# A change to a kernel

A Trainium2 kernel in raw Bass. Each change is traced through the code before it is run; then its result is given, and at the end why.

## The inputs

From the reference program:

~~~python
D_MODEL = 1024
BATCH = 1
SEQ = 512
DEPTH = 1
DEC_BATCH = 8
DEC_SEQ = 1
PAST_LEN = 256
PAGE_SIZE = 128
HEAD_DIM = 64
H_FOX = 8
H_NSA = 8
H_KV = 2
GQA_GROUP = H_NSA // H_KV
W_FOX = H_FOX * HEAD_DIM
W_NSA = H_NSA * HEAD_DIM
W_KV = H_KV * HEAD_DIM
D_FF = 2816
CMP_STRIDE = 16
CMP_LEN = 32
CMP_RATIO = CMP_LEN // CMP_STRIDE
CMP_HIDDEN = HEAD_DIM
SLC_LEN = 64
SLC_TOPN = 16
WINDOW = 512
ROPE_THETA = 10000.0
Q_BLOCK = 128
EPS = 1e-6
NEG = -1e30
FORCE_SCORE = 1e4
N_PAGES = PAST_LEN // PAGE_SIZE
N_POOL = (5 * DEC_BATCH * N_PAGES + 3) // 4
WIN_BUF = min(WINDOW, PAST_LEN)
IN_SPLITS = (W_FOX, W_FOX, W_FOX, H_FOX, W_NSA, 6 * W_KV, 3 * H_NSA)
IN_COLS = W_FOX * 3 + H_FOX + W_NSA + 6 * W_KV + 3 * H_NSA
kernel_name = 'hymba_fox_nsa_macaron_decode_step'
~~~

The reference program's inputs, by name, type and shape:

~~~text
x_prompt: float32 [1, 512, 1024]
x_sample: float32 [8, 1, 1024]
cache_fox_kv: float32 [1, 20, 128, 2, 8, 64]
cache_fox_logf: float32 [1, 20, 128, 8]
cache_nsa_kv: float32 [1, 20, 128, 4, 2, 64]
state_nsa_win_kv: float32 [1, 8, 256, 2, 2, 64]
page_table: int32 [8, 2]
g_ffn1_pre: float32 [1, 1024]
w_ffn1_gate: float32 [1, 1024, 2816]
w_ffn1_up: float32 [1, 1024, 2816]
w_ffn1_down: float32 [1, 2816, 1024]
g_ffn1_post: float32 [1, 1024]
g_mix_pre: float32 [1, 1024]
w_in: float32 [1, 1024, 2848]
b_fox_f: float32 [1, 8]
w_cmpk_1: float32 [1, 2048, 64]
w_cmpk_2: float32 [1, 64, 64]
pe_cmpk: float32 [1, 32, 64]
w_cmpv_1: float32 [1, 2048, 64]
w_cmpv_2: float32 [1, 64, 64]
pe_cmpv: float32 [1, 32, 64]
g_fox_out: float32 [1, 512]
g_nsa_out: float32 [1, 512]
w_out: float32 [1, 1024, 1024]
g_mix_post: float32 [1, 1024]
g_ffn2_pre: float32 [1, 1024]
w_ffn2_gate: float32 [1, 1024, 2816]
w_ffn2_up: float32 [1, 1024, 2816]
w_ffn2_down: float32 [1, 2816, 1024]
g_ffn2_post: float32 [1, 1024]
~~~

## The kernel

This version passes the check below. Parts that the changes do not touch are left out, as marked.

~~~python
from contextlib import ExitStack
import numpy as np
import concourse.bass as bass
from concourse import mybir
F32 = mybir.dt.float32
F32R = mybir.dt.float32r
BF16 = mybir.dt.bfloat16
I32 = mybir.dt.int32
ALU = mybir.AluOpType
ACT = mybir.ActivationFunctionType
AX = mybir.AxisListType
P = 128
D_MODEL, SEQ, DEC, PAST, PAGE = 1024, 512, 8, 256, 128
TOK = SEQ + DEC
HALF = TOK // 2
DH, HF, HN, HKV = 64, 8, 8, 2
D_FF = 2816
CMP_STRIDE, CMP_LEN = 16, 32
THETA, EPS, NEG = 10000.0, 1e-6, -1e30
KT = D_MODEL // P
FT = D_FF // P
QT = SEQ // P
SCALE = DH ** -0.5
GROUPS = (12, 10)
# ... lines 25 to 33 left out
ROWS = DEC * HF
WARM = (34, 28, 20)
HSQ_PE, HSS_AT = 4, 2
# ... lines 37 to 46 left out
N_SEG = X_PAGES * PAGE // CMP_STRIDE
# ... lines 48 to 52 left out
TILES = (["fg"] + ["fq"] * 4 + ["fk"] * 4 + ["fv"] * 4
         + ["nq"] * 4 + ["cmpk", "slck", "wink", "cmpv", "slcv", "winv"])
NPROJ = len(TILES)
ROPED = ("nq", "cmpk", "slck", "wink")
AUXED = ROPED + ("fg", "fv", "slcv", "winv")
STACKED = ("fq", "nq", "fk", "slck", "wink")
STORED = {5 + n: ("fox", n) for n in range(8)}
# ... lines 60 to 63 left out
GAINS = ["ffn1_pre", "ffn1_post", "mix_pre", "out", "mix_post", "ffn2_pre", "ffn2_post"]
FFN_ITEMS = 2 * FT + 2 * 2 * KT
IT_PROJ = FFN_ITEMS
IT_OUT = IT_PROJ + NPROJ
IT_F2 = IT_OUT + KT
N_ITEMS = IT_F2 + FFN_ITEMS
FFN_STEPS = FFN_ITEMS // 2
def const_columns():
    at, out = 0, {}
# ... lines 73 to 87 left out
        part = []
        for kind, g, size, _, gates in ffn_phases():
# ... lines 90 to 110 left out
    def __init__(self, phase, par, m=None, i=None):
        self.kind, self.g, self.size, before, gates = phase
        self.number, self.i, self.par = m, i, par
        self.m = m if i is None else i * 2 + (2 + par)
        self.M = self.m + before
        self.gate = self.m + gates
        self.offset = before + 2 + par
def run_ffn(eng, body):
    for phase in ffn_phases():
# ... lines 120 to 122 left out
        with eng.Fori(0, (size - 4) // 2) as i:
            for par in (0, 1):
                body(Step(phase, par, i=i))
        for m in (size - 2, size - 1):
            body(Step(phase, m % 2, m=m))
def layer_kernel(nc, I, O):
    with ExitStack() as ctx:
        made = {}
        def sem(name):
# ... lines 132 to 146 stand in the diff
        class Region:
            def __init__(self, start, size):
                self.at, self.end = start, start + size
            def put(self, name, shape, dt):
                here = self.at
                size = int(np.prod(shape[1:])) * (2 if dt == BF16 else 4)
                self.at += -(-size // 32) * 32
                assert self.at <= self.end, (name, self.at, self.end)
                return nc.alloc_sbuf_tensor_at(name, shape, dt, offset=here)
        cc, ncol = const_columns()
        kept = cc["causal"][0]
        tile_b = TOK * 4
        fixed = Region(base, 16384)
        C = fixed.put("consts", [P, kept], F32)
        gains = fixed.put("gains", [P, KT * len(GAINS) + 1], F32)
        R1 = fixed.put("token_rstd", [P, TOK], F32)
# ... lines 163 to 177 left out
        H = dense.put("H", [P, KT, TOK], F32)
        xh0 = dense.at
        XH = dense.put("XH", [P, KT, TOK], F32R)
        xl0 = dense.at
        XL = dense.put("XL", [P, KT, TOK], F32R)
        w_at = dense.at
        RAW = dense.put("RAW", [P, 2, 2, KT * P], F32)
        WH = dense.put("WH", [P, 2, KT * P], F32R)
        WL = dense.put("WL", [P, 2, KT * P], F32R)
        a0, asize = dense.end, base + room - dense.end
        ffn = Region(a0, asize)
        UH = ffn.put("UH", [P, GROUPS[0], TOK], F32R)
        UL = ffn.put("UL", [P, GROUPS[0], TOK], F32R)
        Y = ffn.put("Y", [P, KT, TOK], F32)
        GT = ffn.put("GT", [P, 2, TOK], F32)
        UT = ffn.put("UT", [P, 2, TOK], F32)
        ST = ffn.put("ST", [P, 2, TOK], F32)
# ... lines 195 to 200 stand in the diff
        KXN = att.put("KXN", [P, 4, SEQ], F32)
        VTN = att.put("VTN", [P, QT, 2 * P], F32)
        f0 = att.at
# ... lines 204 to 206 left out
        att.at = f0 + 24640
        p0 = att.at
        PTS = att.put("PTS", [P, PT_SLOTS, QT, P], F32)
        t0 = att.at
        TR = att.put("TR", [P, 4, TOK], F32)
        r0 = att.at
        PR = [att.put("PRB", [P, 4, SEQ], F32)]
        att.at = r0 + 4 * tile_b
        pa0 = att.at
# ... lines 216 to 229 left out
        rope = Region(r0, 4 * tile_b)
        RO = rope.put("RO", [P, 2, TOK], F32)
        RC = rope.put("RC", [P, TOK], F32)
        RS = rope.put("RS", [P, TOK], F32)
# ... lines 234 to 240 stand in the diff
        W1 = at("W1", [P, 2, SEGS, 2, DH], xh0 + HKV * X_PAGES * 2 * PAGE * 4)
        HG = at("HG", [P, 2, N_WIN - 1], xh0 + 8192)
        VF = [at("VF0", [P, 8, 512], xh0), at("VF1", [P, 8, 512], xh0 + 16384)]
        SCM = at("SCM", [P, QT, HN, 32], xh0)
        kf_b = -(-16 * NEWK // 32) * 32
        kf0 = xh0 + 66048 - 5 * kf_b
        KF = [at(f"KF{n}", [P, 4, NEWK], kf0 + kf_b * n if n < 5 else xh0 + 32768 + kf_b * (n - 5))
# ... lines 248 to 265 left out
        QBF = at("QBF", [P, 4, DEC * 32], f0)
        PCT = at("PCT", [P, 2, SEQ], f0 + 4096)
# ... lines 268 to 277 stand in the diff
        def const(name):
            a, b = cc[name]
            return C[:, a:b]
        ident, ones = const("ident"), const("ones")
        cos, sin = const("cos"), const("sin")
# ... lines 283 to 288 stand in the diff
            return ap.rearrange("p (a n) -> p a n", a=2)
        def row(t, n):
            if isinstance(n, int):
                return t[:, n, :]
            return t[:, bass.ds(n, 1), :].rearrange("p a n -> p (a n)")
        def view(ap, start, dims):
            return bass.AP(ap.tensor, ap.offset + start, [list(ap.ap[0])] + dims)
# ... lines 296 to 300 left out
        D_F = (0, len(dmas) - FFN_STEPS)
        IT_F = (0, IT_F2)
        def item_width(k):
            if IT_PROJ <= k < IT_F2:
                return KT * P
            M = (k if k < IT_PROJ else k - IT_F2) // 2
            for kind, g, size, before, _ in ffn_phases():
                if before <= M < before + size:
                    return (KT if kind == "gu" else GROUPS[g] // 2) * P
        w_raw = [sem("w_raw0"), sem("w_raw1")]
        w_hi, w_lo = sem("w_hi"), sem("w_lo")
        used = sem("items_used")
# ... lines 313 to 336 stand in the diff
                write(s.M * 2 + (IT_F[f] + 2 + e), (IT_F[f] + e) % 2, slot, count, j, width)
            return item, behind
# ... lines 339 to 349 left out
        POST = {"a": "ffn1_post", "b": "mix_post", "c": "ffn2_post"}
        def score_bank(v):
            return v % 4
        def scale_p(eng, tensor_scalar, u):
# ... lines 354 to 357 left out
            gate, times = (None, {}) if fox else (gates[:, i, c:c + 1], {"op1": ALU.mult})
# ... lines 359 to 373 left out
        def _(sp):
# ... lines 375 to 387 left out
            def stream_ffn(f, skip):
                for phase in ffn_phases():
                    kind, g, size, before, _ = phase
                    first = D_F[f] + before
# ... lines 392 to 394 left out
                    width = I["w_" + name].shape[-1]
# ... lines 396 to 403 left out
            sp.dma_start(gains[:, :], I["gains"]).then_inc(sem("gains_in"), 16)
            sp.dma_start(H[:, 0:2, :], I["x"][:, 0:2, :]).then_inc(sem("x_in0"), 16)
            stream(0, 1)
            for q in range(1, 4):
                sp.dma_start(H[:, 2 * q:2 * q + 2, :], I["x"][:, 2 * q:2 * q + 2, :]).then_inc(
# ... lines 409 to 412 left out
            sp.dma_start(O["win_old"], I["win_old"]).then_inc(sem("old_stored"), 16)
            stream_ffn(0, True)
# ... lines 415 to 421 stand in the diff
            page = [sp.value_load(pages[0:1, n:n + 1], min_val=0, max_val=N_POOL - 1) for n in range(NPAGE)]
            sp.wait_ge(used, IT_OUT)
            sp.wait_ge(w_hi, IT_OUT)
            sp.wait_ge(w_lo, IT_OUT)
            for n in (0, 1):
                for odd in (0, 1):
                    part = slice(64 * odd, 64 * odd + 64)
# ... lines 429 to 444 left out
            first = SEQ // PAGE
# ... lines 446 to 494 left out
            sp.wait_ge(sem("kf_scored"), 1)
            sp.dma_start(VW[:, :, :], I["win_v"]).then_inc(sem("vw_in"), 16)
# ... lines 497 to 503 stand in the diff
        def _(act):
            split, split_behind = splitter(act, "hi")
            def finished(s, t, par, number):
                if number is None or number >= 2:
                    act.wait_ge(sem("acc"), since("acc", s, t - 1))
                nc.scalar.activation(SQ[:, par, :], row(Y, t), ACT.Square).then_inc(sem("ysq"), 1)
                act.wait_ge(sem("ysq"), since("ysq", s, t + 1))
                g = KT * GAINS.index(POST[s])
                col = gains[:, bass.ds(t + g, 1)] if number is None else gains[:, t + g:t + g + 1]
                nc.scalar.activation(row(Y, t), row(Y, t), ACT.Copy, scale=col).then_inc(sem("yg"), 1)
            def rstd(s, kind, factor, dst, done):
                if s == "0":
                    nc.scalar.preload_act_table_set("natural_log_exp_and_others")
                act.wait_ge(sem(kind), since(kind, s, 1))
                e = 1 if factor == 4 else 0
                nc.scalar.activation(two(ST[:, 0, :]), halves(2), ACT.Ln, scale=factor / D_MODEL,
                                     bias=const("eps")[:, e:e + 1]).then_inc(sem(kind + "_ln"), 1)
                act.wait_ge(sem(kind + "_ln"), since(kind + "_ln", s, 1))
                nc.scalar.activation(dst, ST[:, 0, :], ACT.Exp, scale=-0.5).then_inc(sem(done), 1)
            def operands(s, name, arrived):
                for t in range(KT):
                    arrived(t)
                    nc.scalar.activation(XH[:, t, :], H[:, t, :], ACT.Copy, scale=gain(name, t)).then_inc(
# ... lines 527 to 545 stand in the diff
                        act.wait_ge(sem("evac"), since("evac", f, st.M * 2 + 1))
                        if st.number is None or st.gate >= 2:
                            act.wait_ge(sem("hid"), since("hid", f, st.gate - 1))
                        nc.scalar.activation(ST[:, st.par, :], GT[:, st.par, :], ACT.Silu).then_inc(
                            sem("silu"), 1)
                    split_behind(f, st, 1)
                    if st.kind == "gu":
                        act.wait_ge(sem("hid"), since("hid", f, st.gate + 1))
                        nc.scalar.copy(row(UH, st.m), HT[:, st.par, :]).then_inc(sem("hid_hi"), 1)
                    elif st.g == 1:
                        act.wait_ge(sem("evac"), since("evac", f, st.M * 2 + 2))
# ... lines 557 to 560 left out
            def arrived(t):
# ... lines 562 to 613 left out
            def softplus():
                act.wait_ge(sem("lf_abs"), 1)
                nc.scalar.activation(LF[2][32:40, :], LF[1][32:40, :], ACT.Exp, scale=-1.0).then_inc(
                    sem("lf_exp"), 1)
                act.wait_ge(sem("lf_exp"), 1)
                nc.scalar.activation(LF[3][32:40, :], LF[2][32:40, :], ACT.Ln,
                                     bias=ones[32:40, 0:1]).then_inc(sem("lf_ln"), 1)
            def forget_out():
                act.wait_ge(sem("lf_done"), 1)
                act.dma_start(O["logf"], LF[4][32:40, :]).then_inc(sem("lf_stored"), 16)
                act.wait_ge(sem("new_cleared"), 1)
# ... lines 625 to 631 stand in the diff
                    if kind != "fg" and kind not in ROPED:
                        stacks(j)
# ... lines 634 to 673 left out
                                     bias=const("eps")[:, 0:1]).then_inc(sem("oss_ln"), 1)
# ... lines 675 to 680 left out
                    sem("xhi"), 1)
# ... lines 682 to 758 left out
                output_log(g)
            for g in (0, 1):
# ... lines 761 to 774 stand in the diff
            chain = {}
            def link(ins, name="dve_chain"):
                chain[name] = chain.get(name, 0) + 1
                ins.then_inc(sem(name), 1)
                dve.wait_ge(sem(name), chain[name])
            def low(s, name, t):
                dve.wait_ge(sem("xhi"), since("xhi", s, t + 1))
                src = OT if s == "o" else H
                nc.vector.scalar_tensor_tensor(out=XL[:, t, :], in0=src[:, t, :], scalar=gain(name, t),
                                               in1=XH[:, t, :], op0=ALU.mult, op1=ALU.subtract).then_inc(
                    sem("xlo"), 1)
            def token_rstd(s):
                dve.wait_ge(sem("hsq"), since("hsq", s, KT))
                link(nc.vector.tensor_tensor(Y[:, 4:6, :], Y[:, 4:6, :], Y[:, 6:8, :], ALU.add))
# ... lines 789 to 817 stand in the diff
                        nc.vector.tensor_tensor(two(UT[:, st.par, :]), halves(1), two(R1[:, :]),
                                                ALU.mult).then_inc(sem("evac"), 1)
                        split_behind(f, st, 1)
                        dve.wait_ge(sem("silu"), since("silu", f, st.gate + 1))
                        dve.wait_ge(sem("evac"), since("evac", f, st.M * 2 + 2))
                        if st.number is None or st.gate >= 2:
                            dve.wait_ge(sem("hid_lo"), since("hid_lo", f, st.gate - 1))
                        nc.vector.tensor_tensor(HT[:, st.par, :], ST[:, st.par, :], UT[:, st.par, :],
# ... lines 826 to 831 stand in the diff
                    else:
                        nc.vector.tensor_tensor(two(row(Y, st.m)), two(row(Y, st.m)), halves(st.par),
                                                ALU.add).then_inc(sem("evac"), 2)
                    split_behind(f, st, 1)
                run_ffn(dve, body)
            split(0)
# ... lines 838 to 844 left out
            def rope_part(j):
# ... lines 846 to 853 left out
                before = [i for i in STORED if TILES[i] in ROPED and of_kind(i, ROPED) == r - 2]
# ... lines 855 to 902 left out
            def project():
                for j in range(NPROJ + 1):
                    if j < NPROJ:
                        dve.wait_ge(used, IT_PROJ + j + 1)
                        if j >= 4:
# ... lines 908 to 911 left out
                                dve.wait_ge(sem("stack_hi"), of_kind(old, STACKED) + 1)
                            if TILES[old] in AUXED:
# ... lines 914 to 924 stand in the diff
                        if TILES[j] not in ROPED:
                            stacks(j)
# ... lines 927 to 1119 left out
            dve.wait_ge(sem("lf_new"), 1)
            dve.wait_ge(sem("turned_out"), of_kind(NPROJ, ("fg", "fv", "slcv", "winv")))
            attention()
# ... lines 1123 to 1134 stand in the diff
        @block.gpsimd
        def _(pool):
            nc.gpsimd.memset(fg_new[:, :], 0.0)
            nc.gpsimd.memset(cumb[:, :], 0.0).then_inc(sem("new_cleared"), 1)
            def accumulate(s, t, par, number):
                if number == KT - 1:
                    return
                pool.wait_ge(sem("ysq"), since("ysq", s, t + 1))
                if number == 0:
                    nc.gpsimd.tensor_copy(ACC[:, :], SQ[:, 0, :]).then_inc(sem("acc"), 1)
                    return
                pool.wait_ge(sem("acc"), since("acc", s, t))
                nc.gpsimd.tensor_tensor(ACC[:, :], ACC[:, :], SQ[:, par, :], ALU.add).then_inc(
                    sem("acc"), 1)
            def ffn(f, s):
                def body(st):
                    if st.kind == "gu":
                        pool.wait_ge(sem("hid_hi"), since("hid_hi", f, st.gate + 1))
                        nc.gpsimd.tensor_tensor(row(UL, st.m), HT[:, st.par, :], row(UH, st.m),
                                                ALU.subtract).then_inc(sem("hid_lo"), 1)
# ... lines 1155 to 1161 left out
                        pool.wait_ge(sem("projected"), j + 1)
# ... lines 1163 to 1222 left out
        def _(pe):
            def ready(k):
                pe.wait_ge(w_hi, k + 1)
                pe.wait_ge(w_lo, k + 1)
            def products(par, n, xh, xl, slot, first=True, last=True, kt0=0, arrived=None):
                for kt in range(n):
                    if arrived:
                        arrived(kt)
                    cols = slice(kt * P, kt * P + P)
                    for p, (w, x) in enumerate(((WH, xh), (WH, xl), (WL, xh))):
                        for half in (0, 1):
                            q = nc.tensor.matmul(ps[:, 2 * slot + half, 0:HALF], w[:, par, cols],
                                                 x[:, kt0 + kt, half * HALF:(half + 1) * HALF],
                                                 start=first and kt == 0 and p == 0,
                                                 stop=last and kt == n - 1 and p == 2)
                q.then_inc(used, 1)
            def all_partitions(src, slot, start=True, stop=True):
                for half in (0, 1):
                    q = nc.tensor.matmul(ps[:, 2 * slot + half, 0:HALF], ones,
                                         src[:, half * HALF:(half + 1) * HALF], start=start, stop=stop)
                return q
            def keep_warm(count, bank=7):
                for _ in range(count):
                    nc.tensor.matmul(ps[:, bank, :], cumb[:, 0:P], cumb[:, :], start=True, stop=True)
            def first_operands(s, kt):
                if kt >= KT - HSQ_PE:
                    t = kt - (KT - HSQ_PE)
                    if t == 0 and s == "0":
                        pe.wait_ge(sem("consts_in"), 16)
                    pe.wait_ge(sem("hsq"), since("hsq", s, t + 1))
                    all_partitions(Y[:, t, :], 2, start=t == 0, stop=False)
                pe.wait_ge(sem("xlo"), since("xlo", s, kt + 1))
            def token_squares(s, kt):
# ... lines 1256 to 1270 stand in the diff
                        if not first:
                            pe.wait_ge(sem("evac"), since("evac", f, st.M * 2 - (2 if known == 0 else 1)))
                        products(IT_F[f] % 2, KT, XH, XL, 0,
                                 arrived=(lambda kt: first_operands(before, kt)) if first else None)
                        ready(k + 1)
                        if not first:
                            pe.wait_ge(sem("evac"), since("evac", f, st.M * 2))
                        products((IT_F[f] + 1) % 2, KT, XH, XL, 1,
                                 arrived=(lambda kt: token_squares(before, kt)) if first else None)
                        return
                    n = GROUPS[st.g] // 2
                    if known == 0:
                        pe.wait_ge(sem("evac"), since("evac", f, st.M * 2 - 1))
# ... lines 1284 to 1289 stand in the diff
                            arrived = lambda kt, e=e: pe.wait_ge(sem("hid_lo"), since("hid_lo", f, hidden + e * n + kt + 1))
                        ready(k + e)
# ... lines 1292 to 1302 stand in the diff
                    return
                src = TR[:, j % 4, :]
                pe.wait_ge(sem("projected"), j + 1)
                if kind in ROPED:
                    if of_kind(j, ROPED):
                        pe.wait_ge(sem("rope_sin"), of_kind(j, ROPED))
                    for half in (0, 1):
                        q = nc.tensor.matmul(ps[:, 6 + half, 0:HALF], const("rot"),
                                             src[:, half * HALF:(half + 1) * HALF], start=True, stop=True)
                    q.then_inc(sem("turned"), 1)
                    return
                n = of_kind(j, ("fg", "fv", "slcv", "winv"))
                if n:
                    pe.wait_ge(sem("turned_out"), n)
                if kind != "fg":
                    nc.tensor.transpose(ps[0:DEC, 5, 0:P], src[:, SEQ:TOK], ident)
                for i in range(QT):
# ... lines 1320 to 1333 stand in the diff
                W = P * (i + 1)
                if v >= 4:
                    pe.wait_ge(sem("att_exp"), v - 2)
                for j in (0, 1):
                    h, part = unit(v + j)[1], slice(64 * j, 64 * j + 64)
                    QX, KX, k = (QXF, KXF, h // 2) if fox else (QXN, KXN, 2 * br + h // 4)
                    nc.tensor.matmul(ps[:, score_bank(v + j), 0:W], QX[part, h // 2, i * P:i * P + P], KX[part, k, 0:W],
                                     start=True, stop=False, skip_group_check=True)
                for j in (0, 1):
                    h, bank = unit(v + j)[1], ps[:, score_bank(v + j), :]
# ... lines 1344 to 1569 left out
            pe.wait_ge(sem("projected"), NPROJ)
# ... lines 1571 to 1574 left out
            def by_groups(t):
                for g in (0, 1):
                    if t == 1:
                        pe.wait_ge(sem("oss_ln"), g + 1)
                    slot = 2 * (t % 2) + g
                    for kt in range(4 * g, 4 * g + 4):
                        if t == 0:
                            pe.wait_ge(sem("xlo"), since("xlo", "o", kt + 1))
                        cols = slice(kt * P, kt * P + P)
# ... lines 1584 to 1588 left out
                    if t == 0 and g == 0:
                        pe.wait_ge(sem("oacc"), 3)
                        pe.wait_ge(sem("o_new"), 2)
                        all_partitions(OACC[:, 0, :], 2).then_inc(sem("oss"), 1)
                        pe.wait_ge(sem("att_out"), 8)
                        pe.wait_ge(sem("oacc"), 5)
                        all_partitions(OACC[:, 1, :], 3, stop=False)
# ... lines 1596 to 1609 stand in the diff
    pos = np.concatenate([np.arange(SEQ), np.full(DEC, PAST)]).astype(np.float32)
    ang = np.tile(inv, P // (DH // 2))[:, None] * pos[None, :]
    rot = np.zeros((P, P), np.float32)
    for m in range(P):
        low = m % DH < DH // 2
        rot[m + (DH // 2 if low else -(DH // 2)), m] = -1.0 if low else 1.0
# ... lines 1616 to 1630 left out
        for part in range(3):
# ... lines 1632 to 1637 left out
        "eps": np.tile([EPS, 4 * EPS], (P, 1)),
# ... lines 1639 to 1643 left out
    def get(name):
        return np.asarray(x[name])
    def items(w):
        k, n = w.shape
        return w.reshape(k // P, P, n // P, P).transpose(2, 1, 0, 3)
# ... lines 1649 to 1651 left out
    cols = [get("g_" + n)[0].reshape(KT, P).T for n in ("ffn1_pre", "ffn1_post", "mix_pre")]
    cols.append(np.concatenate([get("g_fox_out")[0], get("g_nsa_out")[0]]).reshape(KT, P).T)
    cols += [get("g_" + n)[0].reshape(KT, P).T for n in ("mix_post", "ffn2_pre", "ffn2_post")]
    bias = np.zeros((P, 1), np.float32)
# ... lines 1656 to 1658 left out
        gu = np.stack([items(get(f"w_ffn{f}_gate")[0]), items(get(f"w_ffn{f}_up")[0])], axis=2)
# ... lines 1660 to 1674 left out
    tiles = [fg, w[:, 0:fox], w[:, nq:kv]] + [w[:, kv + P * n:kv + P * n + P] for n in order]
# ... lines 1676 to 1699 left out
OUTPUTS = {"y": (P, KT, TOK), "fox": (8, P, TOK), "logf": (HF, TOK), "nsa": (4, P, TOK), "win": (2, P, TOK),
           "win_old": (DEC * PAST, 2 * P)}
def kernel(**inputs):
# ... lines 1703 to 1706 left out
    I = {n: nc.dram_tensor(f"in_{n}", a.shape, mybir.dt.from_np(a.dtype), kind="ExternalInput").ap()
         for n, a in arrays.items()}
    O = {n: nc.dram_tensor(f"out_{n}", s, F32, kind="ExternalOutput").ap() for n, s in OUTPUTS.items()}
# ... lines 1710 to 1726 left out
~~~

## The check

Each version is built for the chip and then run in the instruction-level simulator with its race detector on. The run must end, and the outputs must be finite and agree with the reference within bounds. A version can fail by a data race, a semaphore race, a deadlock, NaN or inf, wrong values, a read of memory that it has not written, or a refusal by the build. The simulator fills memory that was never written with NaN and refuses most reads of bytes that still belong to an earlier tile.

## Change 1, to the kernel above

~~~diff
--- before.py
+++ after.py
@@ -132,15 +132,25 @@
             if name not in made:
                 made[name] = ctx.enter_context(nc.semaphore(name))
             return made[name]
-        signals = {"xhi": (KT, "0aob"), "xlo": (KT, "0aob"), "hsq": (KT, "0ab"), "hacc": (1, "0ab"),
-                   "hss": (1, "0ab"), "hss_ln": (1, "0ab"), "rstd": (1, "0ab"),
-                   "ysq": (KT, "abc"), "yg": (KT, "abc"), "normed": (KT, "abc"), "mixed": (KT, "abc"),
-                   "acc": (KT - 1, "abc"), "yss": (1, "abc"), "yss_ln": (1, "abc"), "yrstd": (1, "abc"),
-                   "evac": (2 * FFN_STEPS, (0, 1)), "silu": (FT, (0, 1)), "hid": (FT, (0, 1)),
-                   "hid_hi": (FT, (0, 1)), "hid_lo": (FT, (0, 1))}
+        two_halves = {"0": KT, "a": 2 * KT, "o": KT, "b": 2 * KT, "c": 2 * KT}
+        last_halved, once = dict.fromkeys("abc", KT + 1), {"0": 1, "a": 2, "b": 2, "c": 2}
+        ffns = {0: 1, 1: 1}
+        def stages(names, counts, times=1):
+            return {n: times * counts[n] for n in names}
+        signals = {"xhi": stages("0aob", two_halves), "xlo": stages("0aob", two_halves),
+                   "hsq": stages("0ab", two_halves), "hacc": stages("0ab", once), "hss": stages("0ab", once),
+                   "hss_ln": stages("0ab", once), "rstd": stages("0ab", once),
+                   "ysq": last_halved, "yg": last_halved, "normed": stages("abc", two_halves),
+                   "mixed": stages("abc", two_halves), "acc": dict.fromkeys("abc", KT - 1),
+                   "yss": stages("abc", once), "yss_ln": stages("abc", once), "yrstd": stages("abc", once),
+                   "evac": stages((0, 1), ffns, 2 * FFN_STEPS), "silu": stages((0, 1), ffns, FT),
+                   "hid": stages((0, 1), ffns, FT), "hid_hi": stages((0, 1), ffns, FT),
+                   "hid_lo": stages((0, 1), ffns, FT)}
         def since(name, stage, n):
-            each, stages = signals[name]
-            return n + each * stages.index(stage)
+            for s, each in signals[name].items():
+                if s == stage:
+                    return n
+                n += each
         base = 16640
         room = nc.sbuf_usable_end // 32 * 32 - base - 512
         ctx.enter_context(nc.sbuf_tensor("reserved", [P, room // 4], F32))
@@ -195,6 +205,9 @@
         HT = ffn.put("HT", [P, 2, TOK], F32)
         SQ = ffn.put("SQ", [P, 2, TOK], F32)
         ACC = ffn.put("ACC", [P, TOK], F32)
+        early = [(ffn.put(f"EH{n}", [P, KT * P], F32R), ffn.put(f"EL{n}", [P, KT * P], F32R)) for n in (0, 1)]
+        early.append(tuple(nc.alloc_sbuf_tensor_at(name, [P, KT * P], F32R, offset=o)
+                           for name, o in (("EH2", a0 + 10 * tile_b), ("EL2", a0 + 22 * tile_b))))
         att = Region(a0, asize)
         OT = att.put("OT", [P, 8, TOK], F32)
         QXN = att.put("QXN", [P, 4, SEQ], F32)
@@ -234,7 +247,7 @@
         fgr = Region(p0, 12288)
         LF = [fgr.put(f"LF{i}", [P, TOK], F32) for i in range(5)]
         cum_hi = fgr.put("cum_hi", [P, SEQ], BF16)
-        late = nc.alloc_sbuf_tensor_at("late", [P, P + HF * P], F32, offset=pa0)
+        late = nc.alloc_sbuf_tensor_at("late", [P, P + HF * P], F32, offset=a0)
         def at(name, shape, offset):
             return nc.alloc_sbuf_tensor_at(name, shape, F32, offset=offset)
         X = at("X", [P, HKV, X_PAGES, 2, PAGE], xh0)
@@ -268,10 +281,10 @@
         KW = at("KW", [P, DEC, NEWK], f0 + 8192)
         VS = at("VS", [P, NPAGE, P], f0 + 8192 + 4 * DEC * NEWK)
         KD = at("KD", [P, DEC, NEWK], t0)
-        on = Region(t0, 4 * tile_b)
-        OR = on.put("OR", [P, 2, TOK], F32)
+        on = Region(t0 + 2 * tile_b, 2 * tile_b)
+        OR = at("OR", [P, 2, TOK], a0 + 14 * tile_b)
         OACC = on.put("OACC", [P, 2, TOK], F32)
-        OU = at("OU", [P, 2, TOK], pa0)
+        OU = at("OU", [P, 2, TOK], a0 + 12 * tile_b)
         osq = Region(f0 + 8192, 3 * tile_b)
         OSQ = osq.put("OSQ", [P, 3, TOK], F32)
         ps = ctx.enter_context(nc.psum_tensor("ps", [P, 8, 512], F32))
@@ -283,6 +296,8 @@
         def gain(name, t):
             n = KT * GAINS.index(name) + t
             return gains[:, n:n + 1]
+        def columns(h):
+            return slice(h * HALF, (h + 1) * HALF)
         def halves(slot):
             return ps[:, 2 * slot:2 * slot + 2, 0:HALF]
         def two(ap):
@@ -313,24 +328,40 @@
         def raw_behind(f, s, e):
             d = D_F[f] + 1 + s.offset
             return d % 2, s.i * 16 + 16 * (d // 2 + 1), e
+        def border(k):
+            for first in (IT_PROJ, IT_F2):
+                if isinstance(k, int) and first <= k < first + 5:
+                    return k - first
+            return None
+        def weight_tiles(k, par):
+            if border(k) in (0, 1, 2):
+                return [t[:, :] for t in early[border(k)]]
+            return WH[:, par, :], WL[:, par, :]
         def splitter(eng, part):
             def write(k, par, slot, count, j, width):
-                if not isinstance(k, int) or k >= 2:
+                if border(k) is not None:
+                    eng.wait_ge(used, k - border(k) - (0, 0, 0, 0, 1)[border(k)] - (4 if border(k) < 3 else 0))
+                elif not isinstance(k, int) or k >= 2:
                     eng.wait_ge(used, k - 1)
+                hi, lo = weight_tiles(k, par)
                 if part == "hi":
                     eng.wait_ge(w_raw[slot], count)
-                    nc.scalar.copy(WH[:, par, 0:width], RAW[:, slot, j, 0:width]).then_inc(w_hi, 1)
+                    nc.scalar.copy(hi[:, 0:width], RAW[:, slot, j, 0:width]).then_inc(w_hi, 1)
                 else:
                     eng.wait_ge(w_hi, k + 1)
-                    nc.vector.tensor_tensor(WL[:, par, 0:width], RAW[:, slot, j, 0:width],
-                                            WH[:, par, 0:width], ALU.subtract).then_inc(w_lo, 1)
+                    nc.vector.tensor_tensor(lo[:, 0:width], RAW[:, slot, j, 0:width],
+                                            hi[:, 0:width], ALU.subtract).then_inc(w_lo, 1)
             def item(k):
                 if k < N_ITEMS:
                     d, j = where[k]
                     write(k, k % 2, d % 2, 16 * (d // 2 + 1), j, item_width(k))
             def behind(f, s, e):
+                if f == 1 and s.kind == "gu" and s.g == 0 and s.number == 0:
+                    return
                 if s.number is not None:
                     item(IT_F[f] + 2 * s.M + 2 + e)
+                    if f == 0 and s.M == FFN_STEPS - 1 and e == 1:
+                        item(IT_PROJ + 2)
                     return
                 slot, count, j = raw_behind(f, s, e)
                 width = (KT if s.kind == "gu" else GROUPS[s.g] // 2) * P
@@ -415,7 +446,7 @@
             n_in = (NPROJ + 1) // 2
             mid = FFN_STEPS
             stream(mid, 3)
-            sp.wait_ge(sem("rstd"), since("rstd", "a", 1))
+            sp.wait_ge(sem("rstd"), since("rstd", "a", 2))
             sp.dma_start(late[:, :], I["consts"][:, kept:ncol]).then_inc(sem("late_in"), 16)
             stream(mid + 3, n_in - 3)
             sp.wait_ge(sem("pages_in"), 16)
@@ -497,7 +528,11 @@
             sp.wait_ge(sem("d_ot"), 2)
             stream(mid + n_in, KT // 2)
             stream_ffn(1, False)
-            sp.wait_ge(sem("y_stored"), 16 * KT)
+            for h in (0, 1):
+                for t in range(KT):
+                    sp.wait_ge(sem("mixed"), since("mixed", "c", h * KT + t + 1))
+                    sp.dma_start(O["y"][:, t, columns(h)], H[:, t, columns(h)]).then_inc(sem("y_stored"), 16)
+            sp.wait_ge(sem("y_stored"), 16 * 2 * KT)
             sp.wait_ge(sem("lf_stored"), 16)
             sp.wait_ge(sem("old_stored"), 16)
         @block.scalar
@@ -527,19 +562,55 @@
                         sem("xhi"), 1)
                     nc.scalar.activation(Y[:, t, :], H[:, t, :], ACT.Square).then_inc(sem("hsq"), 1)
                 rstd(s, "hss", 1, R1[:, :], "rstd")
+            def half_rstd(s, h, kind, factor, dst, done):
+                act.wait_ge(sem(kind), since(kind, s, h + 1))
+                e = 1 if factor == 4 else 0
+                nc.scalar.activation(ST[:, 0, columns(h)], ps[:, 4 + h, 0:HALF], ACT.Ln, scale=factor / D_MODEL,
+                                     bias=const("eps")[:, e:e + 1]).then_inc(sem(kind + "_ln"), 1)
+                act.wait_ge(sem(kind + "_ln"), since(kind + "_ln", s, h + 1))
+                nc.scalar.activation(dst[:, columns(h)], ST[:, 0, columns(h)], ACT.Exp, scale=-0.5).then_inc(
+                    sem(done), 1)
+            def half_finished(s, h):
+                t = KT - 1
+                act.wait_ge(sem("last_out"), 2 * "abc".index(s) + h + 1)
+                if h == 0:
+                    act.wait_ge(sem("acc"), since("acc", s, t - 1))
+                nc.scalar.activation(SQ[:, t % 2, columns(h)], Y[:, t, columns(h)], ACT.Square).then_inc(sem("ysq"), 1)
+                act.wait_ge(sem("ysq"), since("ysq", s, KT + h))
+                g = KT * GAINS.index(POST[s]) + t
+                nc.scalar.activation(Y[:, t, columns(h)], Y[:, t, columns(h)], ACT.Copy,
+                                     scale=gains[:, g:g + 1]).then_inc(sem("yg"), 1)
             def after(s, name):
-                rstd(s, "yss", 4 if s in "ac" else 1, GT[:, 0, :], "yrstd")
+                factor = 4 if s in "ac" else 1
+                first = {"a": IT_PROJ, "b": IT_F2, "c": None}[s]
+                half_finished(s, 0)
+                half_rstd(s, 0, "yss", factor, GT[:, 0, :], "yrstd")
                 if name is None:
+                    half_finished(s, 1)
+                    half_rstd(s, 1, "yss", factor, GT[:, 0, :], "yrstd")
                     return
-                operands(s, name, lambda t: act.wait_ge(sem("mixed"), since("mixed", s, t + 1)))
+                for h in (0, 1):
+                    for t in range(KT):
+                        act.wait_ge(sem("mixed"), since("mixed", s, h * KT + t + 1))
+                        nc.scalar.activation(XH[:, t, columns(h)], H[:, t, columns(h)], ACT.Copy,
+                                             scale=gain(name, t)).then_inc(sem("xhi"), 1)
+                        nc.scalar.activation(Y[:, t, columns(h)], H[:, t, columns(h)], ACT.Square).then_inc(
+                            sem("hsq"), 1)
+                        if h == 0 and t == 1:
+                            half_finished(s, 1)
+                        elif h == 0 and t == 5:
+                            half_rstd(s, 1, "yss", factor, GT[:, 0, :], "yrstd")
+                        elif h == 1 and t == 3:
+                            split(first + 3)
+                        elif h == 1 and t == 5:
+                            half_rstd(s, 0, "hss", 1, R1[:, :], "rstd")
+                half_rstd(s, 1, "hss", 1, R1[:, :], "rstd")
             def ffn(f, s):
                 def body(st):
                     if st.kind == "down" and st.g == 1 and st.number == 0:
                         nc.scalar.preload_act_table_set("natural_log_exp_and_others")
                     split_behind(f, st, 0)
                     if st.kind == "down" and st.number == KT - 1 and st.g == 1:
-                        act.wait_ge(sem("evac"), since("evac", f, st.M * 2 + 2))
-                        finished(s, st.m, st.par, st.number)
                         split_behind(f, st, 1)
                         return
                     if st.kind == "gu":
@@ -625,7 +696,7 @@
                 nc.scalar.copy(fg_new[32:40, :], LF[4][32:40, SEQ:TOK]).then_inc(sem("lf_new"), 1)
             def project():
                 for j in range(NPROJ):
-                    if j + 2 < NPROJ:
+                    if 2 <= j < NPROJ - 2:
                         split(IT_PROJ + j + 2)
                     act.wait_ge(sem("projected"), j + 1)
                     kind = TILES[j]
@@ -761,14 +832,13 @@
                 output_rstd(g)
             for t in range(KT):
                 split(IT_OUT + t + 2)
-                act.wait_ge(sem("ydone_b"), t + 1)
-                finished("b", t, t % 2, t)
+                if t < KT - 1:
+                    act.wait_ge(sem("ydone_b"), t + 1)
+                    finished("b", t, t % 2, t)
+            split(IT_F2 + 2)
             after("b", "ffn2_pre")
             ffn(1, "c")
             after("c", None)
-            for t in range(KT):
-                act.wait_ge(sem("mixed"), since("mixed", "c", t + 1))
-                act.dma_start(O["y"][:, t, :], H[:, t, :]).then_inc(sem("y_stored"), 16)
         @block.vector
         def _(dve):
             split, split_behind = splitter(dve, "lo")
@@ -789,29 +859,58 @@
                 nc.vector.tensor_tensor(Y[:, 4, :], Y[:, 4, :], Y[:, 5, :], ALU.add).then_inc(
                     sem("hacc"), 1)
                 dve.wait_ge(sem("rstd"), since("rstd", s, 1))
+            def last_out(s, h):
+                t, c = KT - 1, columns(h)
+                if h == 0:
+                    dve.wait_ge(sem("half_done"), "abc".index(s) + 1)
+                else:
+                    dve.wait_ge(used, {"a": IT_PROJ, "b": IT_F2, "c": N_ITEMS}[s])
+                if s == "b":
+                    nc.vector.tensor_tensor(Y[:, t, c], ps[:, 4 + h, 0:HALF], OR[:, 0, c], ALU.mult)
+                    link(nc.vector.tensor_tensor(OU[:, t % 2, c], ps[:, 6 + h, 0:HALF], OR[:, 1, c], ALU.mult))
+                    q = nc.vector.tensor_tensor(Y[:, t, c], Y[:, t, c], OU[:, t % 2, c], ALU.add)
+                else:
+                    q = nc.vector.tensor_tensor(Y[:, t, c], Y[:, t, c], ps[:, 2 + h, 0:HALF], ALU.add)
+                q.then_inc(sem("last_out"), 1)
             def after(s, name):
-                dve.wait_ge(sem("yrstd"), since("yrstd", s, 1))
-                for t in range(KT + 2):
-                    if t < KT:
-                        dve.wait_ge(sem("yg"), since("yg", s, t + 1))
-                        if t >= 2:
-                            dve.wait_ge(sem("mixed"), since("mixed", s, t - 1))
-                        nc.vector.tensor_tensor(UT[:, t % 2, :], Y[:, t, :], GT[:, 0, :], ALU.mult).then_inc(
-                            sem("normed"), 1)
-                    if 1 <= t <= KT:
-                        dve.wait_ge(sem("normed"), since("normed", s, t))
-                        nc.vector.tensor_tensor(H[:, t - 1, :], H[:, t - 1, :], UT[:, (t - 1) % 2, :],
-                                                ALU.add).then_inc(sem("mixed"), 1)
-                    if t >= 2 and name:
-                        low(s, name, t - 2)
+                first = {"a": IT_PROJ, "b": IT_F2, "c": None}[s]
+                last_out(s, 0)
+                for h in (0, 1):
+                    c, n = columns(h), h * KT
+                    dve.wait_ge(sem("yrstd"), since("yrstd", s, h + 1))
+                    for t in range(KT + 2):
+                        if t < KT:
+                            dve.wait_ge(sem("yg"), since("yg", s, t + 1 if t < KT - 1 else KT + h))
+                            if n + t >= 2:
+                                dve.wait_ge(sem("mixed"), since("mixed", s, n + t - 1))
+                            nc.vector.tensor_tensor(UT[:, t % 2, c], Y[:, t, c], GT[:, 0, c], ALU.mult).then_inc(
+                                sem("normed"), 1)
+                        if 1 <= t <= KT:
+                            dve.wait_ge(sem("normed"), since("normed", s, n + t))
+                            nc.vector.tensor_tensor(H[:, t - 1, c], H[:, t - 1, c], UT[:, (t - 1) % 2, c],
+                                                    ALU.add).then_inc(sem("mixed"), 1)
+                        if h == 0 and t == 2:
+                            last_out(s, 1)
+                        if t >= 2 and name:
+                            dve.wait_ge(sem("xhi"), since("xhi", s, n + t - 1))
+                            nc.vector.scalar_tensor_tensor(out=XL[:, t - 2, c], in0=H[:, t - 2, c],
+                                                           scalar=gain(name, t - 2), in1=XH[:, t - 2, c], op0=ALU.mult,
+                                                           op1=ALU.subtract).then_inc(sem("xlo"), 1)
+                        if h == 1 and t == 7 and name:
+                            split(first + 3)
+                    if name:
+                        dve.wait_ge(sem("hsq"), since("hsq", s, n + KT))
+                        link(nc.vector.tensor_tensor(Y[:, 4:6, c], Y[:, 4:6, c], Y[:, 6:8, c], ALU.add))
+                        nc.vector.tensor_tensor(Y[:, 4, c], Y[:, 4, c], Y[:, 5, c], ALU.add).then_inc(sem("hacc"), 1)
                 if name:
-                    token_rstd(s)
+                    dve.wait_ge(sem("rstd"), since("rstd", s, 2))
             def ffn(f, s):
                 def body(st):
                     k = st.M * 2 + IT_F[f]
                     if st.kind == "gu":
                         dve.wait_ge(used, k + 1)
-                        nc.vector.tensor_tensor(two(GT[:, st.par, :]), halves(0), two(R1[:, :]),
+                        nc.vector.tensor_tensor(two(GT[:, st.par, :]), halves(3 if f == 1 and st.number == 1 and st.g == 0
+                                                                              else 0), two(R1[:, :]),
                                                 ALU.mult).then_inc(sem("evac"), 1)
                         split_behind(f, st, 0)
                         dve.wait_ge(used, k + 2)
@@ -826,6 +925,9 @@
                                                 ALU.mult).then_inc(sem("hid"), 1)
                         return
                     split_behind(f, st, 0)
+                    if st.g == 1 and st.number == KT - 1:
+                        split_behind(f, st, 1)
+                        return
                     dve.wait_ge(used, k + 2)
                     if st.g == 0:
                         nc.vector.tensor_copy(two(row(Y, st.m)), halves(st.par)).then_inc(sem("evac"), 2)
@@ -914,11 +1016,13 @@
                                 dve.wait_ge(sem("turned"), of_kind(old, AUXED) + 1)
                             if TILES[old] == "fg":
                                 dve.wait_ge(sem("turned_out"), 1)
-                        nc.vector.tensor_tensor(two(TR[:, j % 4, :]), halves(j % 2), two(R1[:, :]),
+                        nc.vector.tensor_tensor(two(TR[:, j % 4, :]), halves(3 if j == 2 else j % 2), two(R1[:, :]),
                                                 ALU.mult).then_inc(sem("projected"), 1)
+                    if j == 2:
+                        split(IT_PROJ + j + 2)
                     if j > 0 and TILES[j - 1] in ROPED:
                         rope_part(j - 1)
-                    if j < NPROJ - 2:
+                    if 2 < j < NPROJ - 2:
                         split(IT_PROJ + j + 2)
                     if j < NPROJ:
                         dve.wait_ge(sem("projected"), j + 1)
@@ -1123,12 +1227,14 @@
             low("o", "out", 7)
             split(IT_OUT + 1)
             dve.wait_ge(sem("orstd"), 2)
-            for t in range(KT):
+            for t in range(KT - 1):
                 dve.wait_ge(used, IT_OUT + t + 1)
                 nc.vector.tensor_tensor(two(Y[:, t, :]), halves(2 * (t % 2)), two(OR[:, 0, :]), ALU.mult)
                 link(nc.vector.tensor_tensor(two(OU[:, t % 2, :]), halves(2 * (t % 2) + 1), two(OR[:, 1, :]), ALU.mult))
                 nc.vector.tensor_tensor(Y[:, t, :], Y[:, t, :], OU[:, t % 2, :], ALU.add).then_inc(sem("ydone_b"), 1)
                 split(IT_OUT + t + 2)
+            split(IT_F2 + 1)
+            split(IT_F2 + 2)
             after("b", "ffn2_pre")
             ffn(1, "c")
             after("c", None)
@@ -1256,15 +1362,57 @@
                 if kt == HSS_AT:
                     pe.wait_ge(sem("hacc"), since("hacc", s, 1))
                     all_partitions(Y[:, HSQ_PE, :], 2, start=False).then_inc(sem("hss"), 1)
-            def output_squares(s):
-                pe.wait_ge(sem("acc"), since("acc", s, KT - 1))
-                all_partitions(ACC[:, :], 2, stop=False)
-                pe.wait_ge(sem("ysq"), since("ysq", s, KT))
-                all_partitions(SQ[:, (KT - 1) % 2, :], 2, start=False).then_inc(sem("yss"), 1)
+            def half_sums(s, h):
+                bank, c = ps[:, 4 + h, 0:HALF], columns(h)
+                if h == 0:
+                    pe.wait_ge(sem("acc"), since("acc", s, KT - 1))
+                pe.wait_ge(sem("ysq"), since("ysq", s, KT + h))
+                nc.tensor.matmul(bank, ones, ACC[:, c], start=True, stop=False)
+                nc.tensor.matmul(bank, ones, SQ[:, (KT - 1) % 2, c], start=False, stop=True).then_inc(sem("yss"), 1)
+            def half_product(hi, lo, col, x, kt, bank, h, start, stop):
+                cols = slice(col * P, col * P + P)
+                for p, (w, v) in enumerate(((hi, XH if x else UH), (hi, XL if x else UL), (lo, XH if x else UH))):
+                    q = nc.tensor.matmul(ps[:, bank, 0:HALF], w[:, cols], v[:, kt, columns(h)],
+                                         start=start and p == 0, stop=stop and p == 2)
+                return q
+            def border_products(s, first):
+                tiles = [weight_tiles(first + n, None) for n in range(3)]
+                def part(n, kt, h):
+                    return half_product(*tiles[n], kt, True, kt, 2 * (0, 1, 3)[n] + h, h, kt == 0, kt == KT - 1)
+                for n in range(3):
+                    ready(first + n)
+                for h in (0, 1):
+                    for kt in range(KT):
+                        pe.wait_ge(sem("xlo"), since("xlo", s, h * KT + kt + 1))
+                        for n in range(3 if h == 0 or kt < 4 else 2):
+                            q = part(n, kt, h)
+                            if h == 1 and kt == KT - 1:
+                                q.then_inc(used, 1)
+                        if kt >= KT - HSQ_PE:
+                            t = kt - (KT - HSQ_PE)
+                            nc.tensor.matmul(ps[:, 4 + h, 0:HALF], ones, Y[:, t, columns(h)], start=t == 0, stop=False)
+                        if h == 1 and kt == 2:
+                            half_token_squares(s, 0)
+                for kt in range(4, KT):
+                    q = part(2, kt, 1)
+                q.then_inc(used, 1)
+                half_token_squares(s, 1)
+            def half_token_squares(s, h):
+                pe.wait_ge(sem("hacc"), since("hacc", s, h + 1))
+                nc.tensor.matmul(ps[:, 4 + h, 0:HALF], ones, Y[:, HSQ_PE, columns(h)], start=False, stop=True).then_inc(
+                    sem("hss"), 1)
             def ffn(f, before, s):
                 def body(st):
                     k = st.M * 2 + IT_F[f]
                     known = st.number
+                    if st.kind == "gu" and st.g == 0 and f == 1 and known in (0, 1):
+                        if known == 0:
+                            border_products(before, k)
+                            return
+                        ready(k + 1)
+                        pe.wait_ge(sem("evac"), since("evac", f, st.M * 2))
+                        products((IT_F[f] + 1) % 2, KT, XH, XL, 1)
+                        return
                     if st.kind == "gu":
                         first = known == 0 and st.g == 0
                         ready(k)
@@ -1284,6 +1432,23 @@
                     else:
                         pe.wait_ge(sem("evac"), since("evac", f, st.M * 2 - 2))
                     hidden = sum(GROUPS[:st.g])
+                    if st.g == 1 and known == KT - 1:
+                        for h in (0, 1):
+                            for e in (0, 1):
+                                if h == 0:
+                                    ready(k + e)
+                                par = (IT_F[f] + e) % 2
+                                for kt in range(n):
+                                    q = half_product(WH[:, par, :], WL[:, par, :], kt, False, e * n + kt, 2 * st.par + h, h,
+                                                     e == 0 and kt == 0, e == 1 and kt == n - 1)
+                                if h == 1:
+                                    q.then_inc(used, 1)
+                                    if e == 0:
+                                        half_sums(s, 0)
+                            if h == 0:
+                                q.then_inc(sem("half_done"), 1)
+                        half_sums(s, 1)
+                        return
                     for e in (0, 1):
                         arrived = None
                         if known == 0:
@@ -1292,11 +1457,9 @@
                         products((IT_F[f] + e) % 2, n, UH, UL, st.par, first=e == 0, last=e == 1, kt0=e * n,
                                  arrived=arrived)
                 run_ffn(pe, body)
-                output_squares(s)
             pe.wait_ge(sem("new_cleared"), 1)
             keep_warm(WARM[0])
             ffn(0, "0", "a")
-            keep_warm(WARM[1])
             def turn(j):
                 kind = TILES[j]
                 if kind not in AUXED:
@@ -1320,14 +1483,17 @@
                     q = nc.tensor.transpose(ps[:, 4, i * P:i * P + P], src[:, i * P:i * P + P], ident)
                 q.then_inc(sem("turned"), 1)
             def project():
-                for j in range(NPROJ):
+                border_products("a", IT_PROJ)
+                pe.wait_ge(sem("projected"), 2)
+                turn(0)
+                for j in range(3, NPROJ):
                     ready(IT_PROJ + j)
-                    if j >= 2:
-                        pe.wait_ge(sem("projected"), j - 1)
-                    arrived = {0: lambda kt: first_operands("a", kt), 1: lambda kt: token_squares("a", kt)}.get(j)
-                    products((IT_PROJ + j) % 2, KT, XH, XL, j % 2, arrived=arrived)
-                    if j > 0:
-                        turn(j - 1)
+                    pe.wait_ge(sem("projected"), j - 1)
+                    products((IT_PROJ + j) % 2, KT, XH, XL, j % 2)
+                    if j == 3:
+                        pe.wait_ge(sem("projected"), 3)
+                        turn(1)
+                    turn(j - 1)
                 turn(NPROJ - 1)
             def scores(v):
                 fox, _, br, i, _ = unit(v)
@@ -1596,14 +1762,24 @@
                         pe.wait_ge(sem("osq"), 8)
                         all_partitions(OSQ[:, 2, :], 3, start=False).then_inc(sem("oss"), 1)
                 q.then_inc(used, 1)
-            for t in range(KT):
+            for t in range(KT - 1):
                 ready(IT_OUT + t)
                 if t >= 2:
                     pe.wait_ge(sem("ydone_b"), t - 1)
                 by_groups(t)
-            pe.wait_ge(sem("ydone_b"), KT)
-            output_squares("b")
-            keep_warm(WARM[1])
+            ready(IT_OUT + KT - 1)
+            pe.wait_ge(sem("ydone_b"), KT - 2)
+            par = (IT_OUT + KT - 1) % 2
+            for h in (0, 1):
+                for kt in range(KT):
+                    q = half_product(WH[:, par, :], WL[:, par, :], kt, True, kt, 4 + 2 * (kt // 4) + h, h, kt % 4 == 0,
+                                     kt % 4 == 3)
+                    if h == 1 and kt == 3:
+                        half_sums("b", 0)
+                if h == 0:
+                    q.then_inc(sem("half_done"), 1)
+            q.then_inc(used, 1)
+            half_sums("b", 1)
             ffn(1, "b", "c")
 def positions():
     inv = (np.float32(THETA) ** (-np.arange(DH // 2, dtype=np.float32) / np.float32(DH // 2))).astype(np.float32)
~~~

### Trace

**Step 1. Hunks in order.**
- `signals`/`since`: per-stage counts in dicts. `ysq` and `yg` become KT+1; `xhi`, `xlo`, `hsq`, `normed` and `mixed` are doubled in a, b and (where used) c; `evac` stays 2·FFN_STEPS per FFN.
- `early`: EH0/EL0, EH1/EL1 after ACC; EH2/EL2 at a0+10 and a0+22 tiles.
- `late` moves to a0; OR and OU move.
- `columns`, `border`, `weight_tiles`; `write` gets new `used` thresholds; `behind` skips or adds items.
- SP: `late` waits for rstd a 2, and SP stores `y` by halves.
- ACT: half versions of `finished`, `rstd` and `after`; the last down step returns early; project splits shift.
- DVE: `last_out`, halved `after`, last down step returns early, GT from `halves(3)` for one step, project from `halves(3)` for j=2.
- PE: `half_sums`, `border_products`, halved last down step, halved last out tile, two `keep_warm` calls removed.

**Step 2. Space and aliases.** tile_b = 520·4 = 2080. UH is 12 tiles, so EH2 at a0+20800 covers UH rows 10 and 11 (4096 of 4160 bytes); EL2 at a0+45760 covers UL rows 10 and 11. Group 1 has 10 rows, so rows 10 and 11 are idle by then. The write of item IT_PROJ+2 waits `used >= IT_PROJ-4`, long past group 0's down phase. In the attention layout EH2 ends at a0+24896 and OU starts at 24960, so they are disjoint. OR ends at 33280, over KXN and the head of VTN; its writes are in left-out lines. `late` over OT and UH: the DMA follows rstd a 2, after all UH reads; later uses of `late` are left out, so nothing is concluded. Total growth of `ffn` is 16384 bytes; the region's size cannot be formed.

**Step 3. Weight reuse.** Could a border write overwrite WH still in use? Item IT_PROJ+3 (parity 1) needs `used >= IT_PROJ`, so item IT_PROJ-1 is finished. Item IT_PROJ+4 (parity 0) needs `k-4-1 = IT_PROJ-1`, so IT_PROJ-2 is finished. In the last down step `used` rises only under `if h == 1`, after both halves have read that weight. These thresholds are right, and the same arithmetic serves IT_F2. Item coverage for f=1: the out loop and `split(IT_F2 + 1)`, `split(IT_F2 + 2)` give 0 to 2, `split(first + 3)` gives 3, step 0 is skipped, and step 1 gives 4 and 5. None is missing.

**Step 4. PSUM at the border.** The last down step has par 1, so it writes banks 2+h; `last_out` reads `ps[:, 2 + h, ...]` after `half_done` for h=0 and after `used` for h=1. `border_products` uses banks 0-3, 6 and 7, with sums in 4+h. Its first products wait on `xlo`, whose chain runs through `xhi`, `mixed` and `yrstd`; so the yss read of bank 4 is over. For bank 5, the h=1 sums start at kt=4, behind `mixed` of half 1 and so behind the second yrstd. For stage b, the last tile uses banks 4-7 after `ydone_b >= KT-2 = 6`, which is tile 5, the previous user of those banks. `half_sums("b", 0)` rewrites bank 4 after `ysq`, which follows `last_out`. No conflict appears.

**Step 5. Squares without `hsq`.** `border_products` reads `Y[:, t, columns(h)]` with only the `xlo` wait. At kt=4 that covers xhi 4, and ACT issued the square of t=0 ahead of it. The Trainium skill's PSUM page calls the ScalarE queue strict FIFO, so the earlier square has four later pairs behind it. That is FIFO service rather than an explicit wait; a weak suspicion only.

**Step 6. Circular waits in `after`.** ACT at h=0, t=1 enters `half_finished(s, 1)`, having needed mixed 2. DVE produces mixed 2 at t=2, then runs `last_out(s, 1)` in the same trip, waiting for `used` IT_PROJ, which PE reaches after `half_sums(s, 0)`. ACT at t=5 waits for yss 2, which PE issues right after. ACT at h=1, t=5 waits for hss 1, issued by PE at kt=2, needing xlo 3 of half 1 and hacc 1; both come from ACT work already issued. No cycle at stage a.

**Step 7. Counts against `signals`.** ysq: 7 from `finished` and 2 halves, 9 = KT+1. acc: 7, since `number == KT - 1` returns. yss, yrstd and rstd: 2 each in a and b. hid and silu: 12+10 = 22 = FT. These agree.

Now `evac`, declared as `stages((0, 1), ffns, 2 * FFN_STEPS)`. FFN_ITEMS = 44+32 = 76, FFN_STEPS = 38, so since("evac", 1, n) = n + 76. Who increments? Each gu step adds 1 for GT and 1 for UT. Each down step adds 2 by `.then_inc(sem("evac"), 2)`. The new DVE lines are
`if st.g == 1 and st.number == KT - 1:` / `split_behind(f, st, 1)` / `return`
and they stand before those increments. run_ffn gives the last two steps a number, `for m in (size - 2, size - 1)`, so number 7 occurs in down g=1, and the return is taken. Does `last_out` make it up? It ends `q.then_inc(sem("last_out"), 1)`, a different semaphore. So f=0 yields 37·2 = 74, against the declared 76.

**Step 8. Effect in f=0.** Stage 0 adds no base, and no printed wait in f=0 needs 75 or 76: ACT's and PE's last-step waits on the final value are gone. The highest is PE's `since("evac", f, st.M * 2 - 2)` = 72 at M=37. FFN 0 finishes.

**Step 9. Effect in f=1, M=0.** `evac` starts at 74. PE's `border_products` needs no evac. DVE sees `used >= k+1`, evacuates GT (75), then UT (76), then waits `sem("silu"), since("silu", f, st.gate + 1)` = 23. ACT must run Silu first, and before it stands
`act.wait_ge(sem("evac"), since("evac", f, st.M * 2 + 1))`
which is 76 + 1 = 77. The value is 76. Only DVE raises `evac`, and DVE is stuck on silu. PE, at step 1, `pe.wait_ge(sem("evac"), since("evac", f, st.M * 2))`, wants 78 and stops too. No printed instruction can move any of them.

**Step 10. Remaining places.** The `y` stores on SP wait for `mixed` by half, with 16·2·KT for the total, matching 16 DMAs of 16. GT for f=1, number 1 reads `halves(3)`, banks 6 and 7, where part n=2 went; correct. Neither is reached.

**Step 11. Weighing.** The shortfall of 2 in `evac` holds on every schedule and stops ACT and DVE at the first step of the second FFN and PE at step 1. The unwaited `hsq` is only a possibility, and the aliases over OT, KXN and VTN depend on left-out lines. The forecast is that the run hangs in FFN 2 with ACT waiting for 77 and `evac` at 76.

Verdict before the run: it deadlocks (chance of passing: 4 in 100).

### Result

The version deadlocked.

~~~text
DeadlockException: Deadlock detected!
simulate(): machine quiescent with 44 timeline(s) still parked — deadlock:
  core 0 I-1020: parked on SemWait { wait: SyncWait { sync_type: semaphore, id: 102, ant_name: Some("w_hi"), wait_mode: sem_ge_reg, wait_value: None, wait_reg: Some("SP_tmp_1017") }, receive_overhead_ns: 0 }
  core 0 I-10993: parked on SemWait { wait: SyncWait { sync_type: semaphore, id: 149, ant_name: Some("evac"), wait_mode: sem_ge_imm, wait_value: Some(78), wait_reg: None }, receive_overhead_ns: 29 }
~~~

## Trying a fix

Steps 7 and 9 of the trace found this fault. The message's `evac` wait for 78 is PE's wait at step 1 of the second FFN, two above the reachable 76. The `w_hi` line has no value. The declared count per FFN should match the 74 increments.

~~~diff
--- before.py
+++ after.py
@@ -144,5 +144,5 @@
                    "mixed": stages("abc", two_halves), "acc": dict.fromkeys("abc", KT - 1),
                    "yss": stages("abc", once), "yss_ln": stages("abc", once), "yrstd": stages("abc", once),
-                   "evac": stages((0, 1), ffns, 2 * FFN_STEPS), "silu": stages((0, 1), ffns, FT),
+                   "evac": stages((0, 1), ffns, 2 * FFN_STEPS - 2), "silu": stages((0, 1), ffns, FT),
                    "hid": stages((0, 1), ffns, FT), "hid_hi": stages((0, 1), ffns, FT),
                    "hid_lo": stages((0, 1), ffns, FT)}
~~~

With a base of 74, ACT's first wait in FFN 2 becomes 75 and PE's wait becomes 76, both reached by step 0's two evacuations. Waits in FFN 0 stay the same, and the last printed one in FFN 2 asks for 74 + 72. The risk lies in the code not reached before: the halved end of stage c and the stores of `y`, and in races that the deadlock may have hidden. The printed counts there agree, so a pass is expected. Chance of passing: 82 in 100.

The patched version passed the check.

The run confirms the corrected base; the patched version was not run on a chip. The patch cures the fault, adds no order and gives up no overlap or part of the change. The forecast's "the last printed one in FFN 2 asks for 74 + 72" is false: ACT's down-step wait `since("evac", f, st.M * 2 + 2)` asks for 74 + 74 at M=36, which the increments meet. No other printed place needs mending.

## Why change 1 failed

The rule comes from the code: the base that `since` adds for a stage must equal what the earlier stages really add. Before the change the last down step ran the shared body and made its own increments, so every step counted alike and the declared total held. A chip would hang as well (not run), since no engine that could raise the semaphore can proceed.

The trace in hindsight. The forecast before the first run was right; steps 7 and 9 decided it. Two side counts are off. Step 8 gives 72 as the highest first-FFN wait on `evac`, but ACT's down-step wait is 74 at M=36; the 74 increments meet it, so the first FFN still finishes. Step 8 also says that a last-step wait of PE on the final value is gone; the diff removes no `evac` wait from PE, only ACT's. Step 5 counts four pairs behind the square of t=0; the `xlo` wait at kt=4 covers only three whole pairs (t=1 to 3) and the `xhi` copy of t=4.

The patched version changes only the declared count, so its pass settles the doubts of steps 2 and 5 for the simulator: the aliases over OT, KXN and VTN, and the squares read behind `xlo` alone. Both stand in the patched version, and the pass says nothing of a chip. Step 2 rested on left-out lines for `late` and OR and formed no total for the region.

To carry over. When a loop step is moved out of a shared body and returns early, count the increments it no longer makes and compare them with the per-stage total from which later stages compute their waits.
